# A change to a kernel

A Trainium2 kernel in Tile for eight cores. Each change is traced through the code before it is run; then its result is given, and at the end why.

## The inputs

From the reference program:

~~~python
D_MODEL = 1024
BATCH = 1
SEQ = 512
DEPTH = 1
HEAD_DIM = 64
RWKV_HEADS = 12
RWKV_WIDTH = RWKV_HEADS * HEAD_DIM
DECAY_LORA = 64
ICLR_LORA = 64
GATE_LORA = 128
ATTN_GROUPS = ((128, 1), (512, 4), (2048, 16))
HEADS_PER_GROUP = 4
ATTN_HEADS = HEADS_PER_GROUP * len(ATTN_GROUPS)
ATTN_WIDTH = ATTN_HEADS * HEAD_DIM
ATTN_OUT_WIDTH = HEADS_PER_GROUP * HEAD_DIM
ATTN_BLOCK = 128
ROPE_THETA = 10000.0
D_FF = -(-8 * D_MODEL // (3 * 256)) * 256
SHIFT_WIDTH = 3 * RWKV_WIDTH + DECAY_LORA + ICLR_LORA + GATE_LORA
IN_WIDTH = SHIFT_WIDTH + 3 * ATTN_WIDTH + 2 * D_MODEL
NORM_EPS = 1e-6
GN_EPS = 64e-5
kernel_name = "hybrid_rwkv7_dilated_attn_gated_block"
_drawn_inputs = setup_float32
def setup_float32(seed: int = 0) -> dict:
    key = jax.random.key(0)
    ks = iter(jax.random.split(key, 32))
    f32 = jnp.float32
    nrm = lambda shape, sc: jax.random.normal(next(ks), shape, f32) * sc
    L, D, RW = DEPTH, D_MODEL, RWKV_WIDTH
    return {
        "x": nrm((BATCH, SEQ, D), 1.0),
        "c": nrm((BATCH, D), 1.0),
        "w_ada": nrm((L, D, 6 * D), 0.5 * D ** -0.5),
        "b_ada": nrm((L, 6 * D), 0.02),
        "g_pre_mix": 1.0 + nrm((L, D), 0.05),
        "g_post_mix": 1.0 + nrm((L, D), 0.05),
        "w_in": nrm((L, D, IN_WIDTH), D ** -0.5),
        "mu_shift": jax.random.uniform(next(ks), (L, SHIFT_WIDTH), f32, 0.0, 1.0),
        "w0": jax.random.uniform(next(ks), (L, RW), f32, -5.0, -0.5),
        "w2": nrm((L, DECAY_LORA, RW), 0.1 * DECAY_LORA ** -0.5),
        "a0": nrm((L, RW), 0.5),
        "a2": nrm((L, ICLR_LORA, RW), 0.5 * ICLR_LORA ** -0.5),
        "g2": nrm((L, GATE_LORA, RW), GATE_LORA ** -0.5),
        "k_k": 0.85 + nrm((L, RW), 0.05),
        "k_a": 1.0 + nrm((L, RW), 0.05),
        "r_k": nrm((L, RWKV_HEADS, HEAD_DIM), 0.1),
        "lnx_w": 1.0 + nrm((L, RW), 0.05),
        "lnx_b": nrm((L, RW), 0.02),
        "w_a": nrm((L, RW, D), RW ** -0.5),
        "w_b": nrm((L, ATTN_OUT_WIDTH, D), ATTN_OUT_WIDTH ** -0.5),
        "w_out": nrm((L, D, D), D ** -0.5),
        "g_pre_ffn": 1.0 + nrm((L, D), 0.05),
        "g_post_ffn": 1.0 + nrm((L, D), 0.05),
        "w_ffn_in": nrm((L, D, 2 * D_FF), D ** -0.5),
        "w_ffn_out": nrm((L, D_FF, D), D_FF ** -0.5),
    }
def setup_float32(seed=0):
    import zlib
    import numpy as np
    out = dict(_drawn_inputs(seed))
    spreads = {}
    factors = {'g_post_mix': 3.384,
     'w2': 8.0,
     'k_k': 3.272,
     'k_a': 2.807,
     'lnx_w': 4.983,
     'lnx_b': 8.0,
     'g_pre_ffn': 2.806,
     'g_post_ffn': 4.11}
    for name, (base, spread) in spreads.items():
        noise = np.random.default_rng([zlib.crc32(name.encode()), seed]).standard_normal(out[name].shape)
        drawn = base * np.exp(spread * noise) if base else spread * noise
        out[name] = __import__('jax').numpy.asarray(drawn.astype(out[name].dtype))
    for name, factor in factors.items():
        out[name] = (out[name] * factor).astype(out[name].dtype)
    return out
def setup_inputs():
    return {k: jnp.asarray(v).astype(jnp.bfloat16) for k, v in setup_float32(0).items()}
~~~

## The kernel

This version passes the check below. Parts that the changes do not touch are left out, as marked.

~~~python
import numpy as np
import ml_dtypes
from concourse import mybir
import concourse.bass as bass
import concourse.tile as tile
AF = mybir.ActivationFunctionType
OP = mybir.AluOpType
BF = mybir.dt.bfloat16
F32 = mybir.dt.float32
U16 = mybir.dt.uint16
GROUPS = [list(range(8))]
LN2 = 0.6931471805599453
def input_shard_spec():
    return {}
def _consts():
    p = np.arange(128)[:, None]
    q = np.arange(128)[None, :]
    ident = (p == q).astype(np.float32)
    ones2 = (p // 64 == q // 64).astype(np.float32)
    pair = (p % 64 == q % 64).astype(np.float32)
    i2 = (p % 64 == np.arange(64)[None, :]).astype(np.float32)
    c64 = np.arange(64)[None, :]
    up_s = (c64 > p % 64).astype(np.float32)
    lo_s = (c64 < p % 64).astype(np.float32)
    ones = np.ones((128, 128), np.float32)
    cent = ident - ones2 / 64.0
    ca = np.concatenate([ident, ones2, ones2 / 64.0, pair / 1024.0, i2, up_s, lo_s, ones, cent], 1)
    inv = 10000.0 ** (-np.arange(32, dtype=np.float64) / 32)
    def rope(t):
        ang = t[..., None] * inv
        c, s = np.cos(ang), np.sin(ang)
        return np.concatenate([c, c], -1), np.concatenate([-s, s], -1)
    sa = np.arange(128)
    tk = 4 * sa[:, None] + np.arange(4)[None, :]
    cck, ssk = rope(tk.astype(np.float64))
    m = np.arange(128)
    NEG = -1e30
    m1 = np.where(m[None, :] <= m[:, None], 0.0, NEG)
    m2 = np.where((m[None, :] <= m[:, None]) & ((m[:, None] - m[None, :]) % 4 == 0), 0.0, NEG)
    cb = np.concatenate([cck.reshape(128, 256), ssk.reshape(128, 256), m1, m2], 1)
    co = []
    for par in range(2):
        to = 4 * m[:, None] + 2 * np.arange(2)[None, :] + par
        cco, sso = rope(to.astype(np.float64))
        keys = tk.T.reshape(-1)
        d = to[:, :, None] - keys[None, None, :]
        m0 = np.where((d >= 0) & (d <= 128), 0.0, NEG)
        co.append(np.concatenate([cco.reshape(128, 128), sso.reshape(128, 128), m0.reshape(128, 1024)], 1))
    b = lambda a: np.ascontiguousarray(a).astype(ml_dtypes.bfloat16)
    return b(ca), b(cb), b(np.stack(co))
def kernel(tc, ins, outs, dbg=None):
    nc = tc.nc
    ca_np, cb_np, co_np = _consts()
    ca_d = nc.inline_tensor(ca_np, name="cst_a")
    cb_d = nc.inline_tensor(cb_np, name="cst_b")
    co_d = nc.inline_tensor(co_np, name="cst_o")
    x = ins["x"][0]
    w_in = ins["w_in"][0].rearrange("(k p) n -> p k n", p=128)
    w_ada = ins["w_ada"][0].rearrange("(p k) n -> p k n", p=128)
    pid = nc.sync.partition_id()
    off = (pid // 2) * 192 + (pid % 2) * 64
    par = pid % 2
    jh = (pid // 2) * 64
    parp = nc.gpsimd.partition_id() % 2
    pidt = nc.tensor.partition_id()
    from contextlib import ExitStack
    with ExitStack() as es:
        sb = es.enter_context(tc.sbuf_pool(name="sb", bufs=1))
        pa = es.enter_context(tc.psum_pool(name="pa", bufs=4))
        psx = [tc.psum_pool(name="ps0", bufs=4)]
        ps = [psx[0].__enter__()]
        def swap_ps(name, bufs):
            if psx[0] is not None:
                psx[0].__exit__(None, None, None)
            psx[0] = tc.psum_pool(name=name, bufs=bufs)
            ps[0] = psx[0].__enter__()
        TAGS = dict(h2a0="hTo", fa0="xn", rcv0="xt", rcv1="wao", fa1="wae", h2a1="xn", zg="lnn", part="hT", wf="wr", x1="P", prod="tw",
                    wo0="xt", wo1="xn", w2f="ada2", wb="ada1", h2n="sq", h2T="rn", mT="na", YTr="fk", yl0="yl0", su0="enP", su1="ta", su2="tg",
                    fo="kkn", jkz="jk", jkx="jk", jkf="jk", junk2="junk")
        def T(shape, dt, name, bufs=1):
            tag = TAGS.get(name, name)
            if name[:2] in ("Qn", "Sn"):
                tag, bufs = name[:3], 2
            if name[:3] == "tmp":
                tag, bufs = "tmp", 2
            if tag in ("junk", "jk"):
                bufs = 2
            return sb.tile(shape, dt, name=name, tag=tag, bufs=bufs)
        def PS(name):
            return ps[0].tile([128, 512], F32, name=name, tag="bank")
        def PW(name):
            return ps[0].tile([128, 2, 512], F32, name=name, tag="wide")
        def PA(name):
            return pa.tile([128, 512], F32, name=name, tag="abank")
        act = nc.scalar.activation
        pre0 = nc.scalar.preload_act_table_set("exp_and_others")
        crow = T([128, 8], BF, "crow")
        nc.sync.dma_start(crow[:], ins["c"][0].rearrange("(p k) -> p k", p=128))
        xt = T([128, 4, 1024], BF, "xt")
        xv = x.rearrange("(i p) d -> p i d", p=128)
        ada1 = T([128, 8, 256], BF, "ada1")
        rows = lambda n: ins[n][0].rearrange("(k p) -> k p", p=128)
        ca = T([128, 960], BF, "ca")
        prA = T([56, 128], BF, "prA")
        for i in range(4):
            if i == 1:
                nc.sync.dma_start(ada1[:], w_ada[:, :, bass.ds(pid * 256, 256)])
            nc.sync.dma_start(xt[:, i, :], xv[:, i, :])
        nc.sync.dma_start(ca[:, 0:128], ca_d[:, 0:128])
        nc.sync.dma_start(prA[0:48, :], rows("b_ada"))
        nc.sync.dma_start(prA[48:56, :], rows("g_pre_mix"))
        wr = T([128, 8, 640], BF, "wr")
        sm = T([128, 2], F32, "sm")
        mus = ins["mu_shift"][0]
        prB = T([12, 128], BF, "prB")
        prC = T([24, 128], BF, "prC")
        def loads2():
            nc.vector.tensor_copy(wr[:, 0, 384:386], sm[:])
            nc.sync.dma_start(wr[:, :, 384:640], w_in[:, :, 2304:2560])
            nc.sync.dma_start(wr[:, :, 128:256], w_in[:, :, bass.ds(off + 768, 128)])
            nc.sync.dma_start(prB[0:3, :], mus[0:2304].rearrange("(s n) -> s n", n=768)[:, bass.ds(off, 128)])
            nc.sync.dma_start(prB[3:5, :], mus[2304:2560].rearrange("(k p) -> k p", p=128))
            sl = lambda n: ins[n][0][bass.ds(off, 128)].unsqueeze(0)
            nc.sync.dma_start(prB[5:6, :], sl("w0"))
            nc.sync.dma_start(prB[6:7, :], sl("a0"))
            nc.sync.dma_start(wr[:, :, 0:128], w_in[:, :, bass.ds(off, 128)])
            nc.sync.dma_start(prB[7:8, :], sl("k_k"))
            nc.sync.dma_start(prB[8:9, :], sl("k_a"))
# ... lines 129 to 131 left out
            nc.sync.dma_start(prB[11:12, :], sl("lnx_b"))
            nc.sync.dma_start(wr[:, :, 256:384], w_in[:, :, bass.ds(off + 1536, 128)])
        ident = ca[:, 0:128]
        ones2 = ca[:, 128:256]
# ... lines 136 to 143 left out
        def ag(o, i, rep=None, rear=None):
            with tc.collective(replica_groups=GROUPS, shared_outs=[o], sems=1) as cc:
                (r,) = cc.sems
                inc = cc.remote_dma_broadcast_einops(o, i, remote_sem=r, repeat=rep, rearrange=rear)
                cc.wait_inc(r, inc, acquire=[o])
        cn = T([128, 16], F32, "cn")
        nc.vector.memset(cn[:, 0:8], -0.5)
# ... lines 151 to 159 left out
        for q in range(5):
            lastw = nc.tensor.matmul(pw0[:], xt[:, 0, 0:128], xt[:, 0, 0:512], start=True, stop=True)
        pm = PA("pm")
        for i in range(2):
            for k in range(8):
                with tc.issue_after(lastw.ins):
                    lastpm = nc.tensor.matmul(pm[:, i:i + 1], ada1[:, k, 128 * i:128 * i + 128], cT[:, k:k + 1], start=k == 0, stop=k == 7)
        nc.vector.tensor_copy(sm[:], pm[:, 0:2])
        pw0 = PA("warm1")
        with tc.issue_after(lastpm.ins):
            for q in range(11):
                nc.tensor.matmul(pw0[:], xt[:, 0, 0:128], xt[:, 0, 0:512], start=True, stop=True)
        sma = T([128, 8, 2], F32, "sma")
        ag(sma[:], sm[:], rep="R p f -> S p R f")
# ... lines 174 to 182 left out
        Q0, K0, V0, GA, GB = 2560, 3328, 4096, 4864, 5888
        nc.sync.dma_start(wst[:, :, 128:256], w_in[:, :, bass.ds(GA + pid * 128, 128)])
        nc.sync.dma_start(wst[:, :, 256:384], w_in[:, :, bass.ds(GB + pid * 128, 128)])
        nc.sync.dma_start(wst[:, :, 0:64], w_in[:, :, bass.ds(K0 + jh, 64)])
        nc.sync.dma_start(wst[:, :, 64:128], w_in[:, :, bass.ds(V0 + jh, 64)])
        for s, o in enumerate((Q0, Q0 + 256, Q0 + 512, K0 + 256, K0 + 512, V0 + 256, V0 + 512)):
            nc.sync.dma_start(won[:, :, 64 * s:64 * s + 64], w_in[:, :, bass.ds(o + jh, 64)])
        cb = T([128, 768], BF, "cb")
# ... lines 191 to 196 left out
        ada2 = T([128, 8, 512], BF, "ada2")
        nc.sync.dma_start(ada2[:], w_ada[:, :, bass.ds(2048 + pid * 512, 512)])
        wae = T([128, 4, 1024], BF, "wae")
        wao = T([128, 4, 1024], BF, "wao")
        wb = T([128, 2, 1024], BF, "wb")
        wav = ins["w_a"][0].rearrange("(i r) n -> r i n", r=192)
        nc.sync.dma_start(wae[:], wav[0:128])
        nc.sync.dma_start(wao[64:128], wav[128:192])
        nc.sync.dma_start(wb[:], ins["w_b"][0].rearrange("(j p) n -> p j n", p=128))
        xo = T([128, 512], BF, "xo")
        for h in range(2):
            nc.sync.dma_start(xo[64 * h:64 * h + 64, :], x[bass.ds(pid * 64, 64), 512 * h:512 * h + 512])
        wf = T([128, 8, 704], BF, "wf")
        wfv = ins["w_ffn_in"][0].rearrange("(k p) n -> p k n", p=128)
        nc.sync.dma_start(wf[:, :, 0:352], wfv[:, :, bass.ds(pid * 352, 352)])
        nc.sync.dma_start(wf[:, :, 352:704], wfv[:, :, bass.ds(2816 + pid * 352, 352)])
        wov = ins["w_out"][0].rearrange("(n k p) d -> n p k d", n=2, p=128)
        wfo = ins["w_ffn_out"][0]
        WO = []
        def loads3():
            for n in range(2):
                w_ = T([128, 4, 1024], BF, "wo%d" % n)
                WO.append(w_)
                for q in range(2):
                    nc.sync.dma_start(w_[:, 2 * q:2 * q + 2, :], wov[n][:, 2 * q:2 * q + 2, :])
        def loads4():
            w2f = T([128, 3, 1024], BF, "w2f")
            nc.gpsimd.tensor_copy(w2f[:, 0:3, 0:1], OTr[:, 7, 0:3].unsqueeze(2))
            nc.sync.dma_start(w2f[:, 0, :], wfo[bass.ds(pid * 352, 128), :])
            nc.sync.dma_start(w2f[:, 1, :], wfo[bass.ds(pid * 352 + 128, 128), :])
            nc.sync.dma_start(w2f[0:96, 2, :], wfo[bass.ds(pid * 352 + 256, 96), :])
            return w2f
        ss = T([128, 4, 2], F32, "ss")
        sq4 = T([128, 4], F32, "sq4")
        xn = T([128, 4, 1024], BF, "xn")
        rstd = T([128, 4], F32, "rstd")
        ptb = []
        for k2_ in range(4):
            pt = PS("pt")
            ptb.append(pt[:].bitcast(BF))
        for g in range(2):
            for i in (2 * g, 2 * g + 1):
                junk = T([128, 512], BF, "junk")
                junk2 = T([128, 512], BF, "junk2")
                act(junk[:], xt[:, i, 0:512], AF.Square, accum_out=ss[:, i, 0:1])
                nc.vector.scalar_tensor_tensor(junk2[:], xt[:, i, 512:1024], 1.0, xt[:, i, 512:1024], OP.mult, OP.mult, accum_out=ss[:, i, 1:2])
            gsl = slice(2 * g, 2 * g + 2)
# ... lines 244 to 262 left out
        hT = T([128, 8, 512], BF, "hT")
# ... lines 264 to 274 left out
        ET = mybir.EngineType
# ... lines 276 to 278 left out
        HS = [slice(0, 64), slice(64, 128)]
# ... lines 280 to 284 left out
        def proj_mm(s, pj=None, ks=range(8)):
            pj = pj or PS("pj")
            for q, k in enumerate(ks):
                mm(pj[:], wr[:, k, 128 * s:128 * s + 128], hT[:, k, :], start=q == 0, stop=q == 7)
            return pj
        def proj_ev(s, pj):
            tmp = T([128, 514], BF, "tmp%d" % s)
            nc.gpsimd.memset(tmp[:, 0:1], 0.0)
            act(tmp[:, 1:513], pj[:], AF.Copy, scale=C(s))
            o = T([128, 512], BF, "shf%d" % s)
            ve.scalar_tensor_tensor(o[:], pj[:], omm[:, s:s + 1], tmp[:, 0:512], OP.mult, OP.add)
            return o
# ... lines 297 to 303 left out
        C = lambda r: prU[:, r:r + 1]
# ... lines 305 to 326 left out
        tw = T([128, 512], F32, "tw")
# ... lines 328 to 330 left out
        P = T([128, 512], F32, "P")
# ... lines 332 to 352 left out
        WC = T([128, 4], F32, "WC")
        act(WC[:], Pv[:, :, 127], AF.Exp, scale=c2)
        preB = nc.scalar.preload_act_table_set("abs_reciprocal_sqrt_and_small")
        lnn = T([128, 512], F32, "lnn")
# ... lines 357 to 365 left out
        AR = T([128, 4, 2, 128], BF, "AR")
# ... lines 367 to 389 left out
        hTo = T([128, 8, 2, 128], BF, "hTo")
# ... lines 391 to 393 left out
        QK = [T([128, 448], BF, "qk%d" % jr) for jr in range(2)]
        kv0 = T([128, 4, 128], BF, "kv0")
        gsend = T([128, 4, 256], BF, "gsend")
        POS, PST = {}, {}
        hr = lambda k, i: hT[:, k, :].rearrange("p (m i) -> p i m", i=4)[:, i]
        def own(jr, ks):
            if jr not in POS:
                POS[jr] = PA("po")
            for k in ks:
                mm(POS[jr][:, 0:448], hTo[:, k, jr, :], won[:, k, :], start=k == 0, stop=k == 7)
        def own_ev(jr):
            act(QK[jr][:], POS[jr][:, 0:448], AF.Copy)
            rope_q(jr)
        def kv(i):
            if "kv" not in PST:
                PST["kv"] = PA("pkv")
            for k in range(8):
                mm(PST["kv"][:, ck(i)], hr(k, i), wst[:, k, 0:128], start=k == 0, stop=k == 7)
        def kv_ev():
            act(kv0[:], c4(PST["kv"][:]), AF.Copy)
            rope_k()
        def gate(i, ks=range(8)):
            g_ = i // 2
            if g_ not in PST:
                PST[g_] = PA("pst")
            for k in ks:
                mm(PST[g_][:, 256 * (i % 2):256 * (i % 2) + 256], hr(k, i), wst[:, k, 128:384], start=k == 0, stop=k == 7)
        def gate_ev(g_):
            sl_ = slice(2 * g_, 2 * g_ + 2)
            act(gsend[:, sl_, :], PST[g_][:].rearrange("p (i f) -> p i f", f=256), AF.Tanh, scale=0.5)
            nc.gpsimd.tensor_scalar(gsend[:, sl_, :], gsend[:, sl_, :], 0.5, 0.5, OP.mult, OP.add)
        TOK, PTK = {}, {}
        def tok(n):
            src, rhs = {"Vtk": (lambda i: vT[:, ck(i)], cent), "Atk": (lambda i: AR[:, i, 0, :], ident),
                        "Ktk": (lambda i: ka[:, ck(i)], ident), "Btk": (lambda i: bn[:, ck(i)], ident)}[n]
            pt = PTK[n] = PA("ptk")
            for q in range({"Ktk": 2}.get(n, 0)):
                mm(pt[:], ident, ka[:], start=True, stop=True)
            for i in range(4):
                if n == "Vtk":
                    mm(pt[:, ck(i)], src(i), rhs, start=True, stop=True)
                else:
                    nc.tensor.transpose(pt[:].bitcast(BF)[:, ck(i)], src(i), rhs)
        def tok_ev(n):
            o = TOK[n] = T([128, 4, 128], BF, n)
            if n == "Vtk":
                act(o[:], c4(PTK[n][:]), AF.Copy)
            else:
                ve.tensor_copy(o[:], c4(PTK[n][:].bitcast(BF)[:, 0:512]))
        def warm(rhs, n, pool=PA):
            pw_ = pool("warm")
            for q in range(n):
                mm(pw_[:], ident, rhs, start=True, stop=True)
        SC, PSC = {}, {}
        def scores(nme):
            lt, a = {"B0": (ka, 0), "B1": (ka, 1), "A1": (bn, 1)}[nme]
            pb_ = PSC[nme] = [PA("psc") for h in range(2)]
            for i in range(4):
                for h in range(2):
                    mm(pb_[h][:, ck(i)], lt[HS[h], ck(i)], AR[HS[h], i, a, :], start=True, stop=True)
        def scores_ev(nme):
            for h in range(2):
                m = T([128, 4, 128], BF, "%s%d" % (nme, h))
                if h == 0 or nme == "B1":
                    act(m[:], c4(PSC[nme][h][:]), AF.Copy)
                else:
                    ve.tensor_copy(m[:], c4(PSC[nme][h][:]))
                nc.gpsimd.affine_select(m[:], m[:], pattern=[[0, 4], [1, 128]], compare_op=OP.is_gt if nme == "B0" else OP.is_ge, fill=0.0, base=0, channel_multiplier=-1)
                SC[nme, h] = m
        RHa = T([128, 2, 4, 128], BF, "rha")
        RH = [RHa[:, h] for h in range(2)]
        PL = []
        def rhs_():
            pl = PA("pl")
            PL.append(pl)
            for h in range(2):
                for i in range(4):
                    mm(pl[:, 256 * h + 64 * i:256 * h + 64 * i + 64], SC["B0", h][:, i, :], TOK["Vtk"][:, i, 64 * h:64 * h + 64], start=True, stop=True)
        def rhs_ev():
            act(RHa[:, :, :, 0:64], PL[0][:].rearrange("p (h i d) -> p h i d", h=2, d=64), AF.Copy)
        def rhs_cp():
            for h in range(2):
                nc.gpsimd.tensor_copy(RH[h][:, :, 64:128], TOK["Atk"][:, :, 64 * h:64 * h + 64])
# ... lines 477 to 482 left out
        PB = {}
        def bonus():
            pgr = pg8[:].rearrange("p r t -> p (r t)")
            tmp = T([128, 514], BF, "tmp4")
            nc.gpsimd.memset(tmp[:, 0:1], 0.0)
            ve.tensor_scalar_mul(tmp[:, 1:513], pgr, C(4))
            pg = T([128, 512], BF, "shf4")
            ve.scalar_tensor_tensor(pg[:], pgr, omm[:, 4:5], tmp[:, 0:512], OP.mult, OP.add)
            def nxt():
                tg = T([128, 512], BF, "tg")
                actA(tg[:], pg[:], AF.Tanh, scale=0.5)
                nc.gpsimd.tensor_scalar(sg[:], tg[:], 0.5, 0.5, OP.mult, OP.add)
            return nxt
        def bonus_rkk():
            nc.gpsimd.tensor_tensor(rkk[:], rT[:], k2[:], OP.mult)
        def bonus_mm(n):
            PB[n] = PA("pb")
            mm(PB[n][:], ones2r[:] if n == "b" else g2[:], (rkk if n == "b" else sg)[:], start=True, stop=True)
        def bonus_ev():
            ve.tensor_tensor(bv[:], PB["b"][:], vT[:], OP.mult)
            act(gt[:], PB["g"][:], AF.Copy)
            def nxt():
                ve.scalar_tensor_tensor(bv[:], bv[:], C(11), gt[:], OP.add, OP.mult)
            return nxt
# ... lines 507 to 509 left out
        def mod2(i):
            if i == 0:
                PM2.append(PS("pm2"))
                nc.tensor.transpose(PM2[0][:].bitcast(BF)[:, 128:152], prC[:], ident[0:24, 0:24])
            for k in range(8):
                mm(PM2[0][:, i:i + 1], ada2[:, k, 128 * i:128 * i + 128], cT[:, k:k + 1], start=k == 0, stop=k == 7)
        def mod2_ev():
            ve.tensor_copy(prV[:], PM2[0][:].bitcast(BF)[:, 128:152])
            ve.tensor_copy(sm2[:], PM2[0][:, 0:4])
            ag(smb[:], sm2[:], rep="R p f -> S p R f")
        rowb = []
        vec = T([128, 4, 8], BF, "vec")
        PRW = []
        def rows_v():
            md = T([128, 32], F32, "md")
            ve.tensor_add(md[:], smb[:].rearrange("p r f -> p (r f)"), prT[:, 16:48])
            ve.tensor_mul(vec[:, 0, :], md[:, 0:8], prV[:, 0:8])
            ve.scalar_tensor_tensor(vec[:, 1, :], md[:, 16:24], 1.0, prV[:, 8:16], OP.add, OP.mult)
            ve.tensor_copy(vec[:, 2, :], md[:, 8:16])
            ve.tensor_mul(vec[:, 3, :], md[:, 24:32], prV[:, 16:24])
        def rows_mm(v):
            pr2 = PA("prow")
            PRW.append(pr2)
            for j in range(4):
                for h in range(2):
                    mm(pr2[64 * h:64 * h + 64, ck(j)], vec[:, v, 4 * h + j:4 * h + j + 1].broadcast_to([128, 64]), ident, start=True, stop=True)
        def rows_ev(v):
            rb = T([128, 512], BF, "row%d" % v)
            act(rb[:], PRW[v][:], AF.Copy)
            rowb.append(rb)
# ... lines 540 to 546 left out
        OT = T([128, 8, 2, 16], BF, "OT")
        PRE = {}
        QR, VO, QT, PMS, PTS = {}, {}, {}, {}, {}
        def gate_send():
            Gt = T([128, 8, 128], BF, "Gt")
            with tc.collective(replica_groups=GROUPS, shared_outs=[Gt[:]], sems=1) as cc:
                (r,) = cc.sems
                inc = 0
                for h in range(2):
                    inc += cc.remote_dma_broadcast_einops(Gt[64 * h:64 * h + 64], gsend[:, :, 128 * h:128 * h + 128], remote_sem=r, rearrange="R (S a) i f -> S (a i) R f")
                cc.wait_inc(r, inc, acquire=[Gt[:]])
            return Gt
        def rope_k():
            eng = nc.gpsimd
            k0t = T([128, 4, 64], BF, "k0t")
            eng.tensor_tensor(k0t[:], kv0[:, :, 0:64], cck, OP.mult)
            for hf in range(2):
                eng.tensor_tensor(k0r[:, :, 32 * hf:32 * hf + 32], kv0[:, :, 32 - 32 * hf:64 - 32 * hf], ssk[:, :, 32 * hf:32 * hf + 32], OP.mult)
            eng.tensor_tensor(k0r[:], k0r[:], k0t[:], OP.add)
            for dd in range(2):
                eng.tensor_copy(V0d[:, :, dd, :], kv0[:, :, 64:128])
# ... lines 568 to 582 left out
        PAT = {}
        def att_k0():
            pk = PAT["k"] = PA("pk")
            for q in range(2):
                mm(pk[:], ident, ka[:], start=True, stop=True)
            for i in range(4):
                nc.tensor.transpose(pk[:].bitcast(BF)[0:64, ck(i)], k0r[:, i, :], ident)
        def att_k0_ev():
            act(k0T[:], c4(PAT["k"][:].bitcast(BF)[0:64, 0:512]), AF.Copy)
        def att_q(jr):
            pq_ = PAT["q"] = (PA if jr == 0 else PS)("pqT")
            for q in range(1 - jr):
                mm(pq_[:], ident, ka[:], start=True, stop=True)
            for hh in range(5):
                nc.tensor.transpose(pq_[:].bitcast(BF)[0:64, ck(hh)], QR[jr][:, hh, :], ident)
        def att_q_ev(jr):
            QT[jr] = T([64, 5, 128], BF, "qT%d" % jr)
            act(QT[jr][:], c4(PAT["q"][:].bitcast(BF)[0:64, 0:640]), AF.Copy)
        def att_s(jr):
            att_s0(jr)
            att_s1(jr)
        def att_s0(jr):
            qT = QT[jr]
            s0 = PAT["s0"] = PA("s0")
            mm(s0[:], qT[:, 0, :], k0T[:].rearrange("p i t -> p (i t)"), start=True, stop=False)
            mm(s0[:], ident, co[:, 256 + 512 * jr:768 + 512 * jr], start=False, stop=True)
        def att_s1(jr):
            qT = QT[jr]
            s1 = PAT["s1"] = PA("s1")
            mm(s1[:, 0:256], ident, cb[:, 512:768], start=True, stop=False, skip_group_check=True)
            mm(s1[:, 0:128], qT[:, 1, :], qT[:, 3, :], start=False, stop=False, skip_group_check=True)
            mm(s1[:, 128:256], qT[:, 2, :], qT[:, 4, :], start=False, stop=True, skip_group_check=True)
# ... lines 615 to 620 left out
            def nxt():
                Pm = T([128, 768], BF, "Pm%d" % jr)
                sm_ = T([128, 4], F32, "sum%d" % jr)
                act(Pm[:, 0:512], s0[:], AF.Exp, scale=0.125, bias=mx[:, 3:4], accum_out=sm_[:, 0:1])
                act(Pm[:, 512:768], s1[:, 0:256], AF.Exp, scale=0.125, bias=mx[:, 3:4], accum_out=sm_[:, 1:2])
                def nxt2():
                    ve.tensor_add(sm_[:, 2:3], sm_[:, 0:1], sm_[:, 1:2])
                    ve.reciprocal(sm_[:, 3:4], sm_[:, 2:3])
                    ve.tensor_scalar_mul(Pm[:], Pm[:], sm_[:, 3:4])
                    PMS[jr] = Pm
                return nxt2
            return nxt
        def att_pt(jr):
            pPT = PAT["pt"] = PS("pPT")
            for b_ in range(6):
                nc.tensor.transpose(pPT[:].bitcast(BF)[:, ck(b_)], PMS[jr][:, ck(b_)], ident)
        def att_pt_ev(jr):
            PTS[jr] = T([128, 6, 128], BF, "PT%d" % jr)
            ve.tensor_copy(PTS[jr][:], c4(PAT["pt"][:].bitcast(BF)[:, 0:768]))
        def att_pv(jr):
            pO = PAT["o"] = PS("pO")
            for b_ in range(6):
                mm(pO[:, 0:128], V0d[:, b_] if b_ < 4 else VO[jr][:, b_ - 4], PTS[jr][:, b_, :], start=b_ == 0, stop=b_ == 5)
        def att_pv_ev(jr):
            act(OT[:, :, jr, :], PAT["o"][:, 0:128].rearrange("p (s m) -> p s m", m=16), AF.Copy)
        pend = []
        def L(f, *a):
            return lambda: f(*a)
        def flush():
            todo = list(pend)
            pend.clear()
            for f in todo:
                r = f()
                if callable(r):
                    pend.append(r)
        def step(pe, ev, fpe=(), fev=()):
            pe()
            ev()
            flush()
            for f in fpe:
                f()
            pend.extend(fev)
# ... lines 663 to 681 left out
        def off_ev():
            for h in range(2):
                act(OFF[h][:], c6(pN0[h][lo_, 256:512]), AF.Copy)
        def ar1_ev():
            ve.tensor_mul(AR[:, :, 1, :], c4(rT[:]), exP[:, :, 1:129])
        def pre_ln():
            nc.scalar.preload_act_table_set("natural_log_exp_and_others")
        pend.extend([off_ev, L(gate_ev, 0), ar1_ev])
        h4, h8 = range(4), range(4, 8)
        GT = []
# ... lines 692 to 706 left out
        for lev in range(5):
            qn = [T([128, 4, 64], BF, "Qn%d%d" % (h, lev)) for h in range(2)]
            sn = [T([128, 4, 64], BF, "Sn%d%d" % (h, lev)) for h in range(2)]
            pq, px = [], []
            def prod(dst, nme, l_, r_):
                for h in range(2):
                    p_ = PW(nme)
                    dst.append(p_)
                    for i, u in ((0, 0), (2, 1), (1, 0), (3, 1), (2, 0), (0, 1), (3, 0), (1, 1)):
                        mm(p_[HS[u], i // 2, 64 * (i % 2):64 * (i % 2) + 64], l_[h][HS[u], i, :], r_[h][HS[u], i, :], start=True, stop=True)
            def evq():
                for h in range(2):
                    act(w2_(qn[h]), pq[h][:, :, 0:128], AF.Copy)
            def evx():
                for h in range(2):
                    ve.scalar_tensor_tensor(w2_(sn[h]), w2_(cur[h]), 2.0, px[h][:, :, 0:128], OP.mult, OP.add)
# ... lines 723 to 726 left out
        ZX = [T([128, 4, 128], BF, "zx%d" % h) for h in range(2)]
        RR = [T([128, 4, 128], BF, "rr%d" % h) for h in range(2)]
        WQ = T([128, 3, 128], BF, "WQ")
# ... lines 730 to 732 left out
        G = T([128, 3, 128], BF, "G")
        M = {}
        def pe_pz():
            M["z"] = [PS("pz") for h in range(2)]
            for h in range(2):
                for i in range(4):
                    mm(M["z"][h][lo_, ck(i)], cur[h][lo_, i, :], RH[h][lo_, i, :], start=True, stop=True)
        def ev_pz():
            act(ZX[0][lo_], c4(M["z"][0][lo_, :]), AF.Copy)
            ve.tensor_copy(ZX[1][lo_], c4(M["z"][1][lo_, :]))
        def pe_p2():
            M["2"] = [PS("p2") for h in range(2)]
            M["3"] = [PS("p3") for h in range(2)]
            for h in range(2):
                for i in range(4):
                    mm(M["2"][h][hi_, ck(i)], OFF[h][:, i, :], ZX[h][lo_, i, :], start=True, stop=True)
        def ev_p2():
            act(RR[0][hi_], c4(M["2"][0][hi_, :]), AF.Copy)
            ve.tensor_copy(RR[1][hi_], c4(M["2"][1][hi_, :]))
            for h in range(2):
                for i in range(4):
                    mm(M["3"][h][hi_, ck(i)], cur[h][hi_, i, :], RR[h][hi_, i, :], start=False, stop=i == 3, skip_group_check=True)
        def pe_p3():
            for h in range(2):
                for i in range(4):
                    mm(M["3"][h][hi_, ck(i)], cur[h][hi_, i, :], RH[h][hi_, i, :], start=i == 0, stop=False, skip_group_check=True)
        def ev_p3():
            act(ZX[0][hi_], c4(M["3"][0][hi_, :]), AF.Copy)
            ve.tensor_copy(ZX[1][hi_], c4(M["3"][1][hi_, :]))
        def pe_tr():
            Vtk, Ktk, Btk = TOK["Vtk"], TOK["Ktk"], TOK["Btk"]
            pqw = M["qw"] = PS("pqw")
            pP = M["P"] = PS("pP")
            for h in range(2):
                hs = HS[h]
                for i in range(3):
                    mm(pqw[hs, 64 * i:64 * i + 64], Ktk[:, i, hs], Vtk[:, i, hs], start=True, stop=False)
                    mm(pqw[hs, 64 * i:64 * i + 64], Btk[:, i, hs], ZX[h][:, i, 0:64], start=False, stop=True)
                for i in range(1, 3):
                    mm(pP[hs, 64 * (i - 1):64 * i], ident[hs, hs], i2[hs, :], start=True, stop=False)
                    mm(pP[hs, 64 * (i - 1):64 * i], ZX[h][:, i, 64:128], Btk[:, i, hs], start=False, stop=True)
        def ev_tr():
            for h in range(2):
                hs = HS[h]
                ve.tensor_tensor(WQ[hs, :, hs], c6(M["qw"][hs, 0:192]), WC[hs, 0:3].unsqueeze(2).broadcast_to([64, 3, 64]), OP.mult)
                act(Pbd[hs, :, hs], c6(M["P"][hs, 0:128]), AF.Copy)
        def pe_G():
            pG = M["G"] = PS("pG")
            for i in range(1, 4):
                for h in range(2):
                    mm(pG[HS[h], 128 * (i - 1):128 * i], ZX[h][:, i, 64:128], SC["A1", h][:, i, :], start=True, stop=True)
        def ev_G():
            ve.tensor_tensor(G[:], c4(M["G"][:, 0:384]), AR[:, 1:4, 1, :], OP.add)
        S = [None]
        def pe_S(i):
            if i == 1:
                S.append(WQ[:, 0, :])
            M["S"] = PS("pS")
            mm(M["S"][:, 0:128], Pbd[:, i - 1, :], S[i], start=True, stop=True)
        def ev_S(i):
            s_ = T([128, 128], BF, "St%d" % i)
            ve.scalar_tensor_tensor(s_[:], M["S"][:, 0:128], WC[:, i:i + 1], WQ[:, i, :], OP.mult, OP.add)
            S.append(s_[:])
        YT = T([128, 512], BF, "YT")
        PY = {}
        def pe_y(g, u):
            if g not in PY:
                PY[g] = PS("py")
            py, i = PY[g], 2 * g + u
            o = slice(128 * u, 128 * u + 128)
            for h in range(2):
                hs = HS[h]
                mm(py[hs, o], TOK["Vtk"][:, i, hs], SC["B1", h][:, i, :], start=True, stop=False, skip_group_check=True)
                mm(py[hs, o], ZX[h][:, i, 0:64], SC["A1", h][:, i, :], start=False, stop=i == 0, skip_group_check=True)
            if i > 0:
                mm(py[:, o], S[i], G[:, i - 1, :], start=False, stop=True, skip_group_check=True)
        YW, YQ, YL, YR = [], [], [], []
        def ev_y(g):
            py = PY[g]
            cs_ = slice(256 * g, 256 * g + 256)
            ysq = T([128, 256], BF, "ysq%d" % g)
            act(ysq[:], py[:, 0:256], AF.Square)
            YQ.append(ysq)
            yw = T([128, 256], BF, "yw%d" % g)
            ve.scalar_tensor_tensor(yw[:], py[:, 0:256], C(10), gt[:, cs_], OP.mult, OP.mult)
            YW.append(yw)
        def pe_gn(g):
            M["v", g] = PS("pvr")
            mm(M["v", g][:, 0:256], ones64, YQ[g][:], start=True, stop=True)
        def ev_gn(g):
            cs_ = slice(256 * g, 256 * g + 256)
            yl = T([128, 256], F32, "yl%d" % g)
            act(yl[:], M["v", g][:, 0:256], AF.Ln, bias=cn[:, 9:10])
            rs = T([128, 256], BF, "rs%d" % g)
            act(rs[:], yl[:], AF.Exp, scale=-0.5)
            ve.tensor_mul(YW[g][:], YW[g][:], rs[:])
            ve.tensor_add(YT[:, cs_], YW[g][:], bv[:, cs_])
        def nop():
            pass
# ... lines 832 to 851 left out
        def pya(c_):
            p_ = PS("pYa%d" % c_)
            pYa.append(p_)
            for sl_ in range(8):
                w = (wae if sl_ % 2 == 0 else wao)[:, sl_ // 2]
                for n in range(2):
                    o = 512 * n + 256 * c_
                    mm(p_[64 * n:64 * n + 64, 0:256], YTr[:, sl_, :], w[:, o:o + 256], start=sl_ == 0, stop=sl_ == 7)
        nc.gpsimd.memset(wao[0:64], 0.0)
        warm(ka[:], 6, PS)
        nrm0 = xps0()
# ... lines 863 to 868 left out
        att_pt(1)
        att_pt_ev(1)
        att_pv(0)
        att_pv_ev(0)
        att_pv(1)
        att_pv_ev(1)
        pya(0)
        pya(1)
        rows_v()
        preR = nc.scalar.preload_act_table_set("abs_reciprocal_sqrt_and_small")
        actR = act
        OTr = T([128, 8, 32], BF, "OTr")
        ag(OTr[:], OT[:].rearrange("p s j m -> p s (j m)"), rear="R p S f -> S p R f")
        OTn = T([128, 2, 64], BF, "OTn")
        Gt = GT[0]
        GA2 = T([128, 4, 128], BF, "GA2")
        GB2 = T([128, 4, 128], BF, "GB2")
        for n in range(2):
            with tc.issue_after(PRE["rope"].ins):
                nc.gpsimd.tensor_copy(GA2[64 * n:64 * n + 64], Gt[0:64, 4 * n:4 * n + 4, :])
                nc.gpsimd.tensor_copy(GB2[64 * n:64 * n + 64], Gt[64:128, 4 * n:4 * n + 4, :])
        GA2 = GA2[:].rearrange("p r f -> p (r f)")
        GB2 = GB2[:].rearrange("p r f -> p (r f)")
        cc2 = lambda c_: slice(256 * c_, 256 * c_ + 256)
        ve.tensor_tensor(wax[:, cc2(0)], pYa[0][:, 0:256], GA2[:, cc2(0)], OP.mult)
        for h, jp in ((1, 0), (0, 0), (1, 1), (0, 1)):
            hs = HS[h]
            od = OTn[hs, jp, :].rearrange("p (m j r) -> p r j m", j=2, r=2)
            os_ = OTr[hs, 4 * jp + 2 * h:4 * jp + 2 * h + 2, :].rearrange("p r (j m) -> p r j m", j=2)
            if (h, jp) == (1, 1):
                act(od, os_, AF.Copy)
            else:
                (nc.gpsimd if (h, jp) == (0, 1) else ve).tensor_copy(od, os_)
        ve.tensor_tensor(wax[:, cc2(1)], pYa[1][:, 0:256], GA2[:, cc2(1)], OP.mult)
        w2f = loads4()
        es.callback(lambda: psx[0].__exit__(None, None, None))
        mid.close()
        pairf = T([128, 128], F32, "pairf")
        nc.gpsimd.tensor_copy(pairf[:], pairb)
        wf3 = T([128, 8, 64], BF, "wf3")
        for h in range(2):
            nc.gpsimd.tensor_copy(wf3[:, :, 32 * h:32 * h + 32], wf[:, :, 352 * h + 320:352 * h + 352])
        es.enter_context(tc.manual_schedule(engines={ET.PE, ET.DVE, ET.Activation}))
        pYb = [PS("pYb0"), PS("pYb1")]
        for c_ in range(2):
            for j in range(2):
                for n in range(2):
                    o = 512 * n + 256 * c_
                    nc.tensor.matmul(pYb[c_][64 * n:64 * n + 64, 0:256], OTn[:, j, :], wb[:, j, o:o + 256], start=j == 0, stop=j == 1)
            nc.vector.tensor_tensor(mg[:, cc2(c_)], pYb[c_][:, 0:256], GB2[:, cc2(c_)], OP.mult)
            nc.vector.tensor_add(mg[:, cc2(c_)], mg[:, cc2(c_)], wax[:, cc2(c_)])
        for v in range(4):
            rows_mm(v)
        rows_ev(0)
        pmt = PA("pmt")
        pmb = pmt[:].bitcast(BF)
        for c_ in range(2):
            for jj in range(2):
                nc.tensor.transpose(pmb[:, ck(2 * c_ + jj)], mg[:, ck(2 * c_ + jj)], ident)
            act(mT[:, 2 * c_:2 * c_ + 2, :], pmb[:, cc2(c_)].rearrange("p (k t) -> p k t", t=128), AF.Copy)
        rows_ev(1)
        rows_ev(2)
        rows_ev(3)
        gmr, gsr, shr, gfr = rowb
        pZ = [PS("pZ0"), PS("pZ1")]
        for j in range(4):
            for n in range(2):
                for c_ in range(2):
                    for h in range(2):
                        o = 512 * h + 256 * c_
                        nc.tensor.matmul(pZ[c_][64 * h:64 * h + 64, 0:256], mT[:, j, 64 * n:64 * n + 64], WO[n][:, j, o:o + 256],
                                         start=j == 0 and n == 0, stop=j == 3 and n == 1)
        warm(gmr[:], 4)
        def rms_sq(src, st, tag):
            for c_ in range(2):
                jk = T([128, 256], BF, "jk" + tag)
                act(jk[:], src(c_), AF.Square, accum_out=st[:, c_:c_ + 1])
        def rms_rstd(st, tag, f):
            pst_ = PA("pst" + tag)
            for c_ in range(2):
                nc.tensor.matmul(pst_[:, 0:1], pairf[:], st[:, c_:c_ + 1], start=c_ == 0, stop=c_ == 1)
            return f(st[:, 3:4], pst_[:, 0:1], AF.Abs_reciprocal_sqrt, bias=cn[:, 10:11])
        h2n = T([128, 512], BF, "h2n")
        dg = T([128, 128], BF, "dg")
        st3 = [T([128, 4], F32, "st" + t) for t in "zxf"]
        x1 = T([128, 512], F32, "x1")
        zg = T([128, 512], F32, "zg")
        rms_sq(lambda c_: pZ[c_][:, 0:256], st3[0], "z")
        for c_ in (1, 0):
            nc.vector.tensor_tensor(zg[:, cc2(c_)], pZ[c_][:, 0:256], gmr[:, cc2(c_)], OP.mult)
        rms_rstd(st3[0], "z", actR)
        warm(gmr[:], 5)
        for c_ in range(2):
            nc.vector.scalar_tensor_tensor(x1[:, cc2(c_)], zg[:, cc2(c_)], st3[0][:, 3:4], xo[:, cc2(c_)], OP.mult, OP.add)
        rms_sq(lambda c_: x1[:, cc2(c_)], st3[1], "x")
        for c_ in range(2):
            nc.vector.tensor_tensor(h2n[:, cc2(c_)], x1[:, cc2(c_)], gsr[:, cc2(c_)], OP.mult)
        lastB = rms_rstd(st3[1], "x", actR)
        PH = [PS("ph%d" % q) for q in range(4)]
        for q in range(4):
            nc.tensor.matmul(PH[q][:, 0:128], shr[:, ck(q)], ident, start=True, stop=False)
        warm(gmr[:], 2)
        with tc.issue_after(lastB.ins):
            preS = nc.scalar.preload_act_table_set("silu_and_others")
        h2T = T([128, 2, 4, 64], BF, "h2T")
        h2a = [T([128, 8, 4, 64], BF, "h2a%d" % c_) for c_ in range(2)]
        with tc.collective(replica_groups=GROUPS, shared_outs=[h2a[c_][:, :, 2 * jj:2 * jj + 2] for c_ in range(2) for jj in range(2)], sems=4) as cc:
            incs = []
            nc.vector.tensor_scalar(dg[:], ident, st3[1][:, 3:4], None, OP.mult)
            for c_ in range(2):
                for jj in range(2):
                    nc.tensor.matmul(PH[2 * c_ + jj][:, 0:128], h2n[:, ck(2 * c_ + jj)], dg[:], start=False, stop=True)
            for c_ in range(2):
                for jj in range(2):
                    nc.vector.tensor_copy(h2T[:, c_, 2 * jj:2 * jj + 2], PH[2 * c_ + jj][:, 0:128].rearrange("p (k t) -> p k t", t=64))
                    incs.append(cc.remote_dma_broadcast_einops(h2a[c_][:, :, 2 * jj:2 * jj + 2], h2T[:, c_, 2 * jj:2 * jj + 2], remote_sem=cc.sems[2 * c_ + jj], repeat="R p k t -> S p R k t"))
            for c_ in range(2):
                for jj in range(2):
                    cc.wait_inc(cc.sems[2 * c_ + jj], incs[2 * c_ + jj], acquire=[h2a[c_][:, :, 2 * jj:2 * jj + 2]])
        warm(h2n[:], 7)
        fT = T([128, 3, 512], BF, "fT")
        MS = (128, 128, 96)
        P5, P6 = PS("pu5"), PA("pu6")
        PU = [PS("pu%d" % mt) for mt in range(2)]
        PG = [PA("pgf%d" % mt) for mt in range(2)]
        for c_ in range(2):
            for jj in range(2):
                fl = [dict(start=c_ == jj == n == 0, stop=c_ == jj == n == 1) for n in range(2)]
                kk = [4 * n + 2 * c_ + jj for n in range(2)]
                hr = [h2a[c_][:, :, 2 * jj + n, :] for n in range(2)]
# ... lines 999 to 1001 left out
                for n in range(2):
                    for h in range(2):
                        o = 352 * h + 256
                        nc.tensor.matmul(P5[64 * h:64 * h + 64, :], wf[:, kk[n], o:o + 64], hr[n], **fl[n])
                for mt in range(2):
                    for p_, o in ((PU[mt], 128 * mt), (PG[mt], 352 + 128 * mt)):
                        for n in range(2):
                            nc.tensor.matmul(p_[:], wf[:, kk[n], o:o + 128], hr[n], **fl[n])
        def silu(*a):
            with tc.issue_after(preS.ins):
                return act(*a, AF.Silu)
        su = [T([128, 512], BF, "su%d" % mt) for mt in range(3)]
# ... lines 1014 to 1022 left out
        for mt in range(2):
            lastS = silu(su[mt][:], PU[mt][:])
            nc.vector.tensor_tensor(isa(fT[:, mt, :]), sia(PG[mt][:]), sia(su[mt][:]), OP.mult)
        with tc.issue_after(lastS.ins):
            preF = nc.scalar.preload_act_table_set("abs_reciprocal_sqrt_and_small")
        def actF(*a, **k):
            with tc.issue_after(preF.ins):
                return act(*a, **k)
        part = T([128, 4, 4, 256], BF, "part")
        rcv = [T([128, 8, 256], BF, "rcv%d" % c_) for c_ in range(2)]
        groups = [(c_, h, i) for c_ in range(2) for h in range(2) for i in range(4)]
        PFS = {}
        def pf_mm(g, mts):
            c_, h, i = g
            if g not in PFS:
                PFS[g] = (PS if i % 2 == 0 else PA)("pf")
            for mt in mts:
                M = MS[mt]
                lt = fT[0:M, mt, 128 * i:128 * i + 128]
                o = 512 * h + 256 * c_
                nc.tensor.matmul(PFS[g][:, 0:256], lt, w2f[0:M, mt, o:o + 256], start=mt == 2, stop=mt == 1)
        with tc.collective(replica_groups=GROUPS, shared_outs=[rcv[0][:], rcv[1][:]], sems=2) as cc:
            incs = [0, 0]
            for g in groups[:6]:
                pf_mm(g, (2, 0))
            for n_, g in enumerate(groups):
                c_, h, i = g
                pf_mm(g, (1,) if n_ < 6 else (2, 0, 1))
                if i % 2 == 0:
                    nc.vector.tensor_copy(part[:, 2 * c_ + h, i, :], PFS[g][:, 0:256])
                else:
                    act(part[:, 2 * c_ + h, i, :], PFS[g][:, 0:256], AF.Copy)
                last = c_ == 1 and h == 1
                if i == 3 or (last and i == 1):
                    i0 = 2 if last and i == 3 else 0
                    incs[c_] += cc.remote_dma_broadcast_einops(rcv[c_][64 * h + 16 * i0:64 * h + 16 * i + 16], part[:, 2 * c_ + h, i0:i + 1], remote_sem=cc.sems[c_], rearrange="R (S a) i d -> S (i a) R d")
            for c_ in range(2):
                cc.wait_inc(cc.sems[c_], incs[c_], acquire=[rcv[c_][:]])
        pF = []
        for c_ in range(2):
            pf = PS("pF%d" % c_)
            for R in range(8):
                nc.tensor.matmul(pf[:, 0:256], ident, rcv[c_][:, R, :], start=R == 0, stop=R == 7)
            pF.append(pf)
            jk = T([128, 256], BF, "jkf")
            actF(jk[:], pf[:, 0:256], AF.Square, accum_out=st3[2][:, c_:c_ + 1])
            nc.vector.tensor_tensor(zg[:, cc2(c_)], pf[:, 0:256], gfr[:, cc2(c_)], OP.mult)
        rms_rstd(st3[2], "f", actF)
        fo = T([128, 512], BF, "fo")
        ov = outs[0][0].rearrange("(r t) d -> t r d", t=64)
        pcs = [(c_, h) for c_ in range(2) for h in range(2)]
        fa = [T([128, 8, 256], BF, "fa%d" % c_) for c_ in range(2)]
        with tc.collective(replica_groups=GROUPS, shared_outs=[fa[0][:], fa[1][:]], sems=4) as cc:
            incs = []
            for c_ in range(2):
                nc.vector.scalar_tensor_tensor(fo[:, cc2(c_)], zg[:, cc2(c_)], st3[2][:, 3:4], x1[:, cc2(c_)], OP.mult, OP.add)
                for h in range(2):
                    hs = slice(64 * h, 64 * h + 64)
                    incs.append(cc.remote_dma_broadcast_einops(fa[c_][hs], fo[hs, cc2(c_)], remote_sem=cc.sems[2 * c_ + h], repeat="R p d -> S p R d"))
            for q, (c_, h) in enumerate(pcs):
                cc.wait_inc(cc.sems[q], incs[q], acquire=[fa[c_][64 * h:64 * h + 64]])
        for q, (c_, h) in enumerate(pcs):
            (nc.sync if q % 2 == 0 else nc.scalar).dma_start(ov[:, :, 512 * h + 256 * c_:512 * h + 256 * c_ + 256], fa[c_][64 * h:64 * h + 64])
~~~

## The check

Each version is built for the chip and then run in the instruction-level simulator with its race detector on. The run must end, and the outputs must be finite and agree with the reference within bounds. A version can fail by a data race, a semaphore race, a deadlock, NaN or inf, wrong values, a read of memory that it has not written, or a refusal by the build. The simulator fills memory that was never written with NaN and refuses most reads of bytes that still belong to an earlier tile. Tile gives a tile its slot at its first write; tiles of one tag take their slots in the order in which the code first writes them, while other ready work may be reordered; a deadlock over slots is found when the kernel is built.

## Change 1, to the kernel above

~~~diff
--- before.py
+++ after.py
@@ -8,6 +8,7 @@
 BF = mybir.dt.bfloat16
 F32 = mybir.dt.float32
 U16 = mybir.dt.uint16
+from concourse.libnrt import PhysicalAddress, get_dma_mask_from_physical, logical_to_physical_core_id
 GROUPS = [list(range(8))]
 LN2 = 0.6931471805599453
 def input_shard_spec():
@@ -1073,13 +1074,19 @@
         pcs = [(c_, h) for c_ in range(2) for h in range(2)]
         fa = [T([128, 8, 256], BF, "fa%d" % c_) for c_ in range(2)]
         with tc.collective(replica_groups=GROUPS, shared_outs=[fa[0][:], fa[1][:]], sems=4) as cc:
-            incs = []
             for c_ in range(2):
                 nc.vector.scalar_tensor_tensor(fo[:, cc2(c_)], zg[:, cc2(c_)], st3[2][:, 3:4], x1[:, cc2(c_)], OP.mult, OP.add)
-                for h in range(2):
+            for arm in tc.SwitchCoreId([ET.Pool], n=256):
+                rank, base = arm.logical % 8, arm.logical - arm.logical % 8
+                phys = [logical_to_physical_core_id(base + r, arm.node_id_4) for r in range(8)]
+                masks = [get_dma_mask_from_physical(p, phys[0]) for p in phys]
+                assert phys[rank] == arm.pa.phys
+                root = PhysicalAddress.from_phys(phys[0], node_id=arm.node_id_4)
+                for q, (c_, h) in enumerate(pcs):
                     hs = slice(64 * h, 64 * h + 64)
-                    incs.append(cc.remote_dma_broadcast_einops(fa[c_][hs], fo[hs, cc2(c_)], remote_sem=cc.sems[2 * c_ + h], repeat="R p d -> S p R d"))
-            for q, (c_, h) in enumerate(pcs):
-                cc.wait_inc(cc.sems[q], incs[q], acquire=[fa[c_][64 * h:64 * h + 64]])
+                    cc.remote_dma(fa[c_][hs, rank, :], fo[hs, cc2(c_)], remote_sem=cc.sems[q], pid=root.pnc, routing_id=root.rid, dma_engine_mask=masks[rank])
+                if rank == 0:
+                    for q, (c_, h) in enumerate(pcs):
+                        cc.wait_inc(cc.sems[q], sum(m.bit_count() for m in masks), acquire=[fa[c_][64 * h:64 * h + 64]])
         for q, (c_, h) in enumerate(pcs):
             (nc.sync if q % 2 == 0 else nc.scalar).dma_start(ov[:, :, 512 * h + 256 * c_:512 * h + 256 * c_ + 256], fa[c_][64 * h:64 * h + 64])
~~~

### Trace

1. Hunk one imports `PhysicalAddress`, `get_dma_mask_from_physical` and `logical_to_physical_core_id`. Hunk two rewrites the last collective. The loop over `c_` keeps only the two `scalar_tensor_tensor` writes of `fo` (tag "kkn", [128,512] bf16). The four broadcasts become four `cc.remote_dma` calls inside `tc.SwitchCoreId([ET.Pool], n=256)`, each writing `fa[c_][hs, rank, :]` on `root`. The four `wait_inc` calls move under `if rank == 0`. The tiles `fa0` (tag "xn") and `fa1` (tag "wae"), the four semaphores and the four output DMAs keep their names and shapes.

2. The import. The three names are used only within the arm. `masks`, `phys` and `root` are Python values fixed when each arm is traced. The loop names `r` and `p` live inside comprehensions, and `q`, `c_`, `h` and `hs` are rebound before later use. No later line needs an older value of them, since the tail rebinds `q, (c_, h)` from `enumerate(pcs)`.

3. The source. `fo[:, cc2(c_)]` is written for `c_` = 0 as columns 0 to 255 and for `c_` = 1 as columns 256 to 511. The reads are `fo[hs, cc2(c_)]`: q=0 takes partitions 0-63 of columns 0-255, q=1 takes 64-127 of the same columns, q=2 and q=3 take columns 256-511. Are any read bytes unwritten? The four pieces tile exactly the [128,512] that the two VectorE instructions write, and Tile tracks that read after write. This closes for the source.

4. Shapes at the destination. `fa[c_][hs, rank, :]` is [64, 256], and `fo[hs, cc2(c_)]` is [64, 256] of bf16. Both are SBUF and both sides start at partition 0 or 64. Rank 0 writes R=0, rank 3 writes R=3, rank 7 writes R=7, so after eight senders the root's `fa[c_]` has all of [128, 8, 256] written. The senders use disjoint rows of the second axis, so no two write the same bytes.

5. Routing. `root = PhysicalAddress.from_phys(phys[0], ...)` is the same target in every arm of a group, with `base = arm.logical - arm.logical % 8`. In the arm of logical core 0, `rank` is 0 and the target is itself. In the arm of core 5, `rank` is 5 and the target is still core 0. In an arm of logical 13, base is 8 and the target is core 8. Thus every one of the eight ranks sends to rank 0, and no call names rank 1 to 7 as a target. The old lines had `repeat="R p d -> S p R d"`, which delivered to every S.

6. Semaphore counts. For sender r the mask is `masks[r]`, and the root waits for `sum(m.bit_count() for m in masks)` on each of `cc.sems[0..3]`. Can one semaphore's count be filled by the wrong DMA? Each q has its own semaphore and receives one DMA from each of the eight senders. The Trainium skill, on why a DMA raises its semaphore by engine, says that only the complete count means all data landed. If one engine in a mask gives one increment, the total is exactly met when all eight senders are done; the unit increment of this call is not visible in the printed lines. No second DMA of the same sender shares a semaphore within the collective.

7. Root ordering. On rank 0 the four waits stand on Pool and carry `acquire=[fa[c_][64 * h:64 * h + 64]]`. The two sync DMAs (q=0, 2) and the two scalar DMAs (q=1, 3) read exactly those halves of `fa`. With Tile ordering them after the switch, the root reads complete data. The root's result is the values of `fo` from all ranks, as before.

8. Slot reuse at the root. Tag "xn" holds in turn `xn`, `wo1`, `h2a1`, then `fa0`; tag "wae" holds `wae`, `rcv1`, then `fa1`. The last reader of `h2a1` is the FFN matmul loop, and the last of `rcv1` is the `pF` sum at `c_` = 1. Could a remote write arrive before the root frees them? `shared_outs=[fa[0][:], fa[1][:]]` still declares both tiles to the collective, which is the place for a readiness handshake; the printed change does not remove it. Moreover the data of `fo` depends on `rms_rstd(st3[2], "f", actF)`.

9. Now the other seven cores. On rank 3 the arm runs four `remote_dma` calls and skips `if rank == 0`. Who writes `fa[0]` and `fa[1]` on rank 3? Looking for every writer under those names: `fa = [T([128, 8, 256], BF, "fa%d" % c_) ...]` only declares; the `remote_dma` destination is on the root; there is no memset and no other copy. By step 5 nobody targets rank 3. So on ranks 1 to 7 neither tile receives a byte.

10. Do those ranks still read the tiles? The closing loop is outside the switch: `(nc.sync if q % 2 == 0 else nc.scalar).dma_start(ov[...], fa[c_][64 * h:64 * h + 64])`. It has no rank test. Rank 3 therefore issues all four, q=0 reading `fa[0][0:64]` through q=3 reading `fa[1][64:128]`, each a [64, 8, 256] block, with no acquire ever executed there.

11. What lies in those bytes on rank 3? For `fa0` the slot last held `h2a1`, [128,8,4,64] bf16, 4096 bytes per partition, the same length as `fa0`'s 8*256*2 = 4096. For `fa1` the slot last held `rcv1`, also 4096 bytes per partition. So the read meets finite values of an earlier tile, not fresh NaN. The stated check refuses a read of bytes that still belong to an earlier tile. If it did not, rank 3's `ov` would carry `h2a1` and `rcv1` contents in place of the block's output, which would be wrong values if that core's output is compared.

12. Is there a way out? Some arm names `fa` as destination and some arm acquires it, and a traced write in the builder's record would satisfy Tile's ordering at build time. That explains why a build refusal is not forced, but at run time ranks 1 to 7 execute neither. Only a check that looks at rank 0 alone, together with a simulator that treats the slot as handed over by the mere declaration of `shared_outs`, would let it through; the printed lines do not show that.

13. Deadlock. Ranks 1 to 7 have no wait left in this collective, and rank 0's counts are supplied by all eight arms. No cycle appears. The Trainium skill does not say how the switch treats semaphore cleanup on ranks that do not wait, so a semaphore fault there stays possible but unsupported.

14. Weighing. The gather to the root is consistent in shape, source and count. The fault met first on any schedule is the unconditional output DMA on ranks 1 to 7 from `fa0` and `fa1`, whose slots still hold `h2a1` and `rcv1`. Wrong values on those ranks come second to it, and a semaphore complaint third. The forecast is a refused read of another tile's data.

Verdict before the run: it reads memory that it has not written, or goes out of bounds (chance of passing: 24 in 100).

### Result

The version read memory that it had not written, or went out of bounds.

~~~text
concourse.bass_interp.WorkerFailure: Worker process crashed during simulation: 2 (exit code 1), 3 (exit code 1), 4 (exit code 1), 5 (exit code 1), 6 (exit code 1), 7 (exit code 1), 8 (exit code 1)
Worker 2 raised RuntimeError: Attempt to read data for sbuf tensor fa0_1753 (id: 215) accessed memory that's potentially conflicting with
- h2a1_1518 (line 89, id: 203)
(The other workers' errors are in this exception's `raised`, and on stderr.)
~~~

## Trying a fix

Steps 9 to 11 found this fault: worker 2's message names fa0_1753 (id 215) read over h2a1_1518 (line 89, id 203), and workers 2 to 8 are seven cores, likely ranks 1 to 7. Only the root may run the output DMAs, so they need an arm test.

~~~diff
--- before.py
+++ after.py
@@ -1089,4 +1089,6 @@
                     for q, (c_, h) in enumerate(pcs):
                         cc.wait_inc(cc.sems[q], sum(m.bit_count() for m in masks), acquire=[fa[c_][64 * h:64 * h + 64]])
-        for q, (c_, h) in enumerate(pcs):
-            (nc.sync if q % 2 == 0 else nc.scalar).dma_start(ov[:, :, 512 * h + 256 * c_:512 * h + 256 * c_ + 256], fa[c_][64 * h:64 * h + 64])
+        for arm in tc.SwitchCoreId([ET.Pool], n=256):
+            if arm.logical % 8 == 0:
+                for q, (c_, h) in enumerate(pcs):
+                    nc.gpsimd.dma_start(ov[:, :, 512 * h + 256 * c_:512 * h + 256 * c_ + 256], fa[c_][64 * h:64 * h + 64])
~~~

Ranks 1 to 7 no longer read fa0 or fa1. The root's four reads follow the join, where the largest announced count is waited for, and the Pool queue holds both the switch and the DMAs. The main risk is that seven cores now write no output: if the check compares every core's copy, it fails there. A smaller risk is a second switch outside a collective. Chance of passing: 62 in 100.

The patched version passed the check.

The run confirms that the refused reads are gone; the version was not run on a chip. The patch cures the fault, and the comparison needs no output from ranks 1 to 7, which now write none. It gives up the split of the output DMAs over sync and scalar. "Only the root may run the output DMAs" is too strong: delivering `fa` to every rank would also serve.

## Why change 1 failed

In most cases a core may read through a tile only bytes of its own memory that some write to that tile, its own or a peer's, has put there. The check's stated rule refuses a read of bytes that still belong to an earlier tile, and declaring a tile in `shared_outs` is no write. Before the change `repeat="R p d -> S p R d"` delivered every sender's block to every rank, so the unconditional output DMAs found their data everywhere.

On a chip (not run) the same reads would return `h2a1` leftovers through `fa0` and `wae` leftovers through `fa1` and store them on ranks 1 to 7; rank 0's data is complete either way.

The trace in hindsight. The forecast was right. Steps 9 and 10 decided it, with the part of step 11 that concerns `fa0` and `h2a1`; its 4096 bytes recount correctly.

Step 11 is false where it names `rcv1`, first in "for `fa1` the slot last held `rcv1`" and again in what `ov` would carry. `TAGS` gives `rcv1="wao"` and `fa1="wae"`, so the printed earlier tile of that slot is `wae`. Step 8 makes the same slip in "tag "wae" holds `wae`, `rcv1`, then `fa1`", and step 14 repeats it.

The failing run settles step 12's doubt: declaring `shared_outs` does not hand the bytes over. Step 12 is false that ranks 1 to 7 "execute neither": their arms do run the `remote_dma` calls that name `fa`, but the bytes land on the root, and the acquire is a declaration that no rank executes. The patched version leaves the block's output unwritten on ranks 1 to 7 and still passes, so the comparison does not need it there. Step 6 left the unit increment open.

Step 7 is false that the four waits stand on Pool: by default `cc.wait_inc` executes nothing and makes this core's later accesses to the acquired buffers wait for the count. Steps 10 and 13 are false in leaving ranks 1 to 7 without an acquire or a wait: the closing DMAs come after the join, where they wait for the largest count over the arms, and the join pads the other ranks up to it. So in the failing version those DMAs are released on ranks 1 to 7 although no byte has arrived there.

To carry over. When a broadcast is narrowed to fewer receiving cores, look for each later read of the destination that the other cores still execute, and ask who writes those bytes on the cores that no longer receive.
